# A change to a kernel

A Trainium2 kernel in raw Bass. Each change is traced through the code before it is run; then its result is given, and at the end why.

## The inputs

From the reference program:

~~~python
D_MODEL = 1024
BATCH = 1
SEQ = 256
DEPTH = 2
N_MEM = 256
RMS_EPS = 1e-6
MAX_POS_OFFSET = 1024
MASK_VALUE = -1e30
SSM_GROUPS = 32
SSM_GROUP_CH = 16
SSM_WIDTH = SSM_GROUPS * SSM_GROUP_CH
SSM_STATE = 64
MLA_HEADS = 8
MLA_Q_RANK = 512
MLA_KV_RANK = 256
MLA_NOPE = 64
MLA_ROPE = 32
MLA_V = 64
MLA_WIDTH = MLA_HEADS * MLA_V
ROPE_THETA = 10000.0
Q_BLOCK = 128
HG_HEADS = 4
HG_DK = 128
HG_DV = 128
HG_WIDTH = HG_HEADS * HG_DK
HG_CHUNK = 64
X_HEADS = 4
X_HEAD_DIM = 128
X_WIDTH = X_HEADS * X_HEAD_DIM
D_FF = -(-(8 * D_MODEL) // (3 * 256)) * 256
N_BRANCH = 3
IN_SPLITS = [SSM_WIDTH, MLA_Q_RANK, MLA_KV_RANK, MLA_ROPE,
             HG_HEADS * HG_DK, HG_HEADS * HG_DK, HG_HEADS * HG_DV, HG_HEADS * HG_DV,
             N_BRANCH * D_MODEL]
D_IN = sum(IN_SPLITS)
HEAD_DIM = 64
A_HEADS = 8
A_KV = 1
A_WINDOW = 128
A_QBLOCK = 128
B_HEADS = 8
B_KV = 2
CMP_LEN = 32
CMP_STRIDE = 16
CMP_HIDDEN = 256
SLC_LEN = 64
SLC_TOPN = 8
WIN_LEN = 512
B_QBLOCK = 128
C_HEADS = 16
def setup_inputs(seed=0):
    out = dict(first_inputs(seed))
    for name, value in second_inputs(seed + 1).items():
        if name != "x":
            out[name + "_2"] = value
    return out
def setup_inputs(seed=0):
    import zlib
    import numpy as np
    out = dict(_drawn_inputs(seed))
    spreads = {}
    factors = {'ssm_lam_re': 64.0,
     'ssm_lam_im': 3.712,
     'ssm_b_re': 5.275,
     'ssm_b_im': 5.169,
     'ssm_c_re': 5.256,
     'ssm_c_im': 5.194,
     'ssm_log_step': 3.943,
     'mla_q_norm': 8.0,
     'mla_kv_norm': 4.61,
     'norm_cross': 7.441,
     'norm_mem': 4.862,
     'b_ada_2': 8.0,
     'norm_g_2': 8.0,
     'a_sinks_2': 22.211,
     'cmp_pe_k_2': 8.0,
     'cmp_w1_k_2': 5.437,
     'cmp_w2_k_2': 5.116,
     'cmp_pe_v_2': 8.0,
     'final_g_2': 7.38}
    for name, (base, spread) in spreads.items():
        noise = np.random.default_rng([zlib.crc32(name.encode()), seed]).standard_normal(out[name].shape)
        drawn = base * np.exp(spread * noise) if base else spread * noise
        out[name] = __import__('jax').numpy.asarray(drawn.astype(out[name].dtype))
    for name, factor in factors.items():
        out[name] = (out[name] * factor).astype(out[name].dtype)
    return out
~~~

## The kernel

This version passes the check below. Parts that the changes do not touch are left out, as marked.

~~~python
from contextlib import ExitStack
import itertools
import math
import numpy as np
import concourse.bass as bass
from concourse import mybir
F32 = mybir.dt.float32
I32 = mybir.dt.int32
U8 = mybir.dt.uint8
ALU = mybir.AluOpType
ACT = mybir.ActivationFunctionType
AXX = mybir.AxisListType.X
# ... lines 13 to 79 left out
    at, cols, n = {}, [], 0
    for name, a in parts.items():
        at[name] = (n, n + a.shape[1])
# ... lines 83 to 99 left out
        self.at = {n: first + i for i, n in enumerate(names)}
# ... lines 101 to 129 left out
        self.at = {p[0]: i for i, p in enumerate(pieces)}
# ... lines 131 to 178 left out
class Attention:
    def __init__(self, units, jobs, ojobs, sems, probs, turned, stats, ident, base=0):
        self.u, self.jobs, self.ojobs = units, jobs, ojobs
        self.negmax_ready, self.rows_ready = sems
        self.probs, self.turned, self.stats, self.ident = probs, turned, stats, ident
# ... lines 184 to 188 left out
    def pe(self, nc, pe, i, between):
# ... lines 190 to 198 left out
        if 0 <= i - LAG < len(self.u):
            j = i - LAG
            u = self.u[j]
            b = self.jobs.begin(pe, f"{u['name']} turned")
# ... lines 203 to 209 left out
        if 0 <= i - LAG - 1 < len(self.u):
# ... lines 211 to 216 left out
            self.jobs.evacuated(pe, f"{u['name']} turned")
# ... lines 218 to 220 left out
            for s, v in enumerate(vs):
                n = v.shape[0]
                t0 = P if s and u["keys"][0] <= P else 0
                ins = nc.tensor.matmul(b[:, t0:S], v, self.turned[0:n, j % 2, s, t0:S],
# ... lines 225 to 227 left out
    def act(self, nc, act, i):
        if 0 <= i - LAG < len(self.u):
            j = i - LAG
            u = self.u[j]
            b = self.jobs.full(act, f"{u['name']} turned")
            n = min(P, u["keys"][0])
            ins = nc.scalar.activation(self.turned[0:n, j % 2, 0, :], b[0:n, 0:S], ACT.Copy)
            if u["keys"][1] > P:
                t0 = P if u["keys"][0] <= P else 0
                ins = nc.scalar.activation(self.turned[:, j % 2, 1, t0:S], b[:, S + t0:2 * S], ACT.Copy)
            self.jobs.release(ins, f"{u['name']} turned")
# ... lines 239 to 297 left out
PAIR_LAG = 2
class PairAttention:
    def __init__(self, units, jobs, ojobs, sems, psum, scratch, stats, ident, base=0):
        self.u, self.jobs, self.ojobs, self.psum = units, jobs, ojobs, psum
        self.negmax_ready, self.rows_ready = sems
        self.probs, self.turned = scratch
        self.stats, self.ident, self.base = stats, ident, base
        self.steps = len(units) + PAIR_LAG + 1
# ... lines 306 to 308 left out
    def row(self, i, h, t, n):
        at = 768 * (i % (PAIR_LAG + 1)) + (128 * h if t == 0 else 256 + 256 * h)
        return self.probs[:, at:at + n]
    def column(self, i, s):
        at = 768 * (i % 2) + 512 * s
        return self.turned[:, at:at + (256 if s else 512)].rearrange("p (h t) -> p h t", h=2)
    def banks(self, name):
        b = [self.jobs.at[f"{name} scores {n}"] % WORK_BANKS for n in range(2)]
        if b[1]:
            return [(self.psum[:, b[0]:b[0] + 2, :], slice(0, 2))]
        return [(self.psum[:, b[n]:b[n] + 1, :], slice(n, n + 1)) for n in range(2)]
    def bank(self, name, n):
        return self.jobs.bank(self.jobs.at[f"{name} scores {n}"] % WORK_BANKS)
    def pe(self, nc, pe, i):
        if 0 <= i - PAIR_LAG - 1 < len(self.u):
            self.outputs(nc, pe, i - PAIR_LAG - 1)
        if i < len(self.u):
            self.scores(nc, pe, (i,))
        if 0 <= i - PAIR_LAG < len(self.u):
            self.turn(nc, pe, i - PAIR_LAG)
    def outputs(self, nc, pe, j):
# ... lines 330 to 334 left out
        for s in range(len(vs)):
            self.jobs.evacuated(pe, f"{u['name']} turned {s}")
# ... lines 337 to 351 left out
        for at in range(last + 1):
# ... lines 353 to 361 left out
    def turn(self, nc, pe, j):
        u = self.u[j]
        for s in range(-(-u["keys"][1] // P)):
            b = self.jobs.begin(pe, f"{u['name']} turned {s}")
# ... lines 366 to 375 left out
    def act(self, nc, act, i):
        if 0 <= i - PAIR_LAG < len(self.u):
            self.copies(nc, act, i - PAIR_LAG)
        if i < len(self.u):
            self.exponentials(nc, act, i)
    def copies(self, nc, act, j):
        u = self.u[j]
        for s in range(-(-u["keys"][1] // P)):
            b = self.jobs.full(act, f"{u['name']} turned {s}")
# ... lines 385 to 388 left out
            self.jobs.release(ins, f"{u['name']} turned {s}")
# ... lines 390 to 403 left out
    def dve(self, nc, dve, link, i):
# ... lines 405 to 408 left out
        if 0 <= i - PAIR_LAG - 1 < len(self.u):
            self.stored(nc, dve, i - PAIR_LAG - 1)
# ... lines 411 to 466 left out
def pair_jobs(units, fill=None):
    names = []
    for i in range(len(units) + PAIR_LAG + 1):
        if i < len(units):
            names += [f"{units[i]} scores {n}" for n in range(2)]
        if 0 <= i - PAIR_LAG < len(units):
            u = units[i - PAIR_LAG]
            names += [f"{u} turned {s}" for s in range(1 if u.endswith("cmp") else 2)]
        names += [x for x in (fill or {}).get(i, []) if not x.startswith(("silu", "part"))]
    return names
def tensor_helpers(nc, pe, jobs, ojobs, ring, m):
# ... lines 478 to 487 left out
    def sum_squares_after(name, source, squares, before, summed, nth, outputs, between=None):
# ... lines 489 to 542 left out
    def ada_turned(layer, n):
        b = ojobs.begin(pe, f"ada{layer}{n} turned")
# ... lines 545 to 550 left out
def ada_store(V, dve, link, m, ojobs, layer, n):
    name = f"ada{layer}{n} turned"
# ... lines 553 to 555 left out
    at = ROWS["b_ada"][0] + 4 * n
# ... lines 557 to 574 left out
def attention_jobs(units, fill=None):
    names = []
    for i in range(len(units) + LAG + 1):
# ... lines 578 to 580 left out
        if 0 <= i - LAG < len(units):
            names.append(f"{units[i - LAG]} turned")
# ... lines 583 to 626 left out
def layer_plan(layer, before):
# ... lines 628 to 647 left out
    for _, turned, scored, fill in MLA_VISITS:
        names += [f"{MLA_UNITS[i]} turned {s}" for i in turned for s in range(2)]
# ... lines 650 to 659 left out
def layer_o_plan(layer):
    names = ["square latents", "hg out 0", "hg out 1", "ssm out 0", "ssm out 1"] + [f"mla heads{c}" for c in range(4)]
    names += ["square xc", "mem heads0", "mem heads1", "square xf"]
    return names + [f"ada{l}{n} turned" for l, n in ADA_GAP[layer]]
# ... lines 664 to 722 left out
        at, n = ROWS[name]
# ... lines 724 to 749 left out
def first_block_layer(nc, block, layer, a, m, sems, books):
# ... lines 751 to 755 left out
    sig, next_sig = sems["named"][layer], sems["named"][layer + 1]
# ... lines 757 to 804 left out
    probs, turned = m["probs"], m["turned"]
# ... lines 806 to 809 left out
        at, _ = ROWS[name]
# ... lines 811 to 877 left out
        at = down_half(half, g)
# ... lines 879 to 888 left out
    for c in range(MLA_H // 2):
        def strip(h, width, c=c):
            at = width * ((2 * c + h) % (P // width))
            return slice(at, at + width)
# ... lines 893 to 917 left out
    mem = Attention(mem_units, jobs, ojobs, att_sems, probs, turned, m["stats"], ident,
                    base=layer * UNITS + len(mla_units))
    @block.tensor
    def _(pe):
# ... lines 922 to 983 left out
        for n, part in enumerate(("re", "im")):
            b = jobs.begin(pe, f"bT {part}")
# ... lines 986 to 989 left out
        for n, part in enumerate(("re", "im")):
            b = jobs.begin(pe, f"cT {part}")
# ... lines 992 to 1043 left out
        def level_job(level):
# ... lines 1045 to 1048 left out
            for h in range(HG_H):
# ... lines 1050 to 1056 left out
                else:
                    for t, g in itertools.product(range(TT), range(2)):
                        at = slice(t * P + HALF * g, t * P + HALF * g + HALF)
                        whole = slice(h * S + at.start, h * S + at.stop)
# ... lines 1061 to 1091 left out
        def ssm_in(i):
# ... lines 1093 to 1099 left out
            for c in range(2):
                for n in range(GROUP):
                    at = slice(32 * n, 32 * n + 32)
# ... lines 1103 to 1106 left out
        def ssm_out(i):
# ... lines 1108 to 1110 left out
            for nth, (w, by, part) in enumerate(((0, 0, 0), (2, 1, 1), (1, 1, 0), (1, 0, 1))):
                for n in range(GROUP):
                    at = slice(32 * n, 32 * n + 32)
                    ins = nc.tensor.matmul(ssm_out.bank[at, (i % 2) * S:(i % 2) * S + S], cT[:, w, i, at],
                                           products[(2 * i + n // 2) % 3][by][:, n % 2, part, :],
# ... lines 1116 to 1202 left out
        for outputs, turned, scored, names in MLA_VISITS:
            for i in outputs:
                mla.outputs(nc, pe, i)
            for i in turned:
# ... lines 1207 to 1284 left out
        for part in ADA_GAP[layer]:
            ada_turned(*part)
# ... lines 1287 to 1340 left out
    def _(act):
# ... lines 1342 to 1357 left out
        if layer == 0:
# ... lines 1359 to 1361 left out
            for half in range(2):
                at = slice(half * D // 2, (half + 1) * D // 2)
# ... lines 1364 to 1373 left out
        root(rstd[:, 0:S], "square x", slice(0, S), D).then_inc(sig["root"], 1)
# ... lines 1375 to 1428 left out
        if layer == 0:
            root(rstd[:, S:2 * S], "square mem", slice(0, S), D).then_inc(sig["mem_root"], 1)
        for n in range(2):
            copy(f"hq{n}", hq[:, n * 512:(n + 1) * 512], func=ACT.Silu)
        nc.scalar.activation(c_act, col("c", 0, KT), ACT.Silu).then_inc(sig["c_silu"], 1)
# ... lines 1434 to 1465 left out
        for n in range(len(HG_STEPS)):
# ... lines 1467 to 1477 left out
            if n == 6:
                tables(0)
                root(rstd[:, 0:S], "square latents", slice(0, S), QR, ojobs)
                root(rstd[:, S:2 * S], "square latents", slice(S, 2 * S), KVR, ojobs).then_inc(sig["root"], 1)
                act.wait_ge(sig["units_made"], len(EARLY))
                nc.scalar.activation(hg, hg, ACT.Silu)
# ... lines 1484 to 1492 left out
        for n in range(2):
            root(E[1][:, n * 512:(n + 1) * 512], f"hg square {n}", slice(0, 512), P).then_inc(sig["root"], 1)
# ... lines 1495 to 1517 left out
        for _, turned, scored, _ in MLA_VISITS:
            for i in turned:
# ... lines 1520 to 1552 left out
        root(rstd[:, 0:S], "square xc", slice(0, S), D, ojobs).then_inc(sig["root"], 1)
# ... lines 1554 to 1562 left out
        root(rstd[:, 0:S], "square xf", slice(0, S), D, ojobs).then_inc(sig["root"], 1)
# ... lines 1564 to 1575 left out
        for u in range(FF_STEPS + DOWN_STEPS):
# ... lines 1577 to 1583 left out
            if u < FF_STEPS:
                act.wait_ge(sig["combined"], u + 1)
                nc.scalar.activation(whole[:, 0], whole[:, 0], ACT.Silu).then_inc(sig["gate_silu"], 1)
# ... lines 1587 to 1611 left out
    def _(dve):
# ... lines 1613 to 1671 left out
        refine("square x", 1, [(slice(0, S), rstd[:, 0:S], D)])
# ... lines 1673 to 1708 left out
        def inputs_made():
# ... lines 1710 to 1717 left out
            for c, op in enumerate((ALU.subtract, ALU.add)):
                dst = Bm[c].rearrange("p (j g h) -> p j g h", j=NPAIR, g=2)
                for g in range(2):
                    at = slice(64 * g, 64 * g + 64)
# ... lines 1722 to 1738 left out
        for h in range(HG_H):
            at = slice(h * S, (h + 1) * S)
# ... lines 1741 to 1752 left out
        if layer == 0:
            refine("square mem", 1, [(slice(0, S), rstd[:, S:2 * S], D)], signal="mem_root")
# ... lines 1755 to 1876 left out
        for n in range(len(HG_STEPS)):
# ... lines 1878 to 1918 left out
            if n == 7:
                early_store("hg d")
                refine("square latents", 2, [(slice(0, S), rstd[:, 0:S], QR),
                                             (slice(S, 2 * S), rstd[:, S:2 * S], KVR)], ojobs)
# ... lines 1923 to 1925 left out
        for t, A in enumerate((A0, A1)):
            for g in range(2):
                at = slice(HALF * g, HALF * g + HALF)
# ... lines 1929 to 1931 left out
        def hg_gate():
            for n in range(2):
                at = slice(n * 512, (n + 1) * 512)
                refine(f"hg square {n}", 3 + n, [(slice(0, 512), E[1][:, at], P)])
# ... lines 1936 to 2057 left out
        for _, turned, scored, _ in MLA_VISITS:
# ... lines 2059 to 2131 left out
        def residual(prefix, before=None):
# ... lines 2133 to 2177 left out
        refine("square xc", 5, [(slice(0, S), rstd[:, 0:S], D)], ojobs)
# ... lines 2179 to 2204 left out
        def mix_down(u, which):
            c = u - FF_STEPS
            def quarter(m_, half, g):
                w = ring.arrived(dve, f"down{c}.{g}")
                at = slice(down_half(half, g).start - 8 * g, down_half(half, g).stop - 8 * g)
# ... lines 2210 to 2240 left out
        refine("square xf", 6, [(slice(0, S), rstd[:, 0:S], D)], ojobs)
# ... lines 2242 to 2267 left out
            jobs.evacuated(dve, f"c{u}")
            b = jobs.full(dve, f"d{u}")
            jobs.release(V.tensor_tensor(whole[:, :, 0, 1, :], by_two(four), by_two(b[:, 0:S]), ALU.add), f"d{u}")
            jobs.evacuated(dve, f"d{u}")
            dve.sem_inc(sig["combined"], 1)
            if u + 1 < FF_STEPS:
                mix_ff(u + 1, (3,))
            dve.wait_ge(sig["gate_silu"], u + 1)
            link(V.tensor_tensor(ffT[:, 2 * u:2 * u + 2, :].rearrange("p m (n t) -> p m n t", n=2), whole[:, 0],
                                 whole[:, 1], ALU.mult))
            dve.sem_inc(sig["ff_ready"], 1)
            if u in (4, 8):
                mix_down_tokens(u // 4 - 1, range(4))
            if u == 9:
                mix_down_tokens(2, (0,))
            if u < 2:
                ada_store(V, dve, link, m, ojobs, *ADA_GAP[layer][u])
        mix_down_tokens(2, (1, 2, 3))
        for u in range(FF_STEPS, FF_STEPS + DOWN_STEPS):
            mix_down(u, (3,))
            c = 2 * (u - FF_STEPS)
            x = [[xT[:, c + m_, n * P:(n + 1) * P] for n in range(2)] for m_ in range(2)]
            def add(to, what):
                return V.tensor_tensor(to, to, what, ALU.add)
            dve.wait_ge(sig["parts_copied"], UNITS_AHEAD + u + 1)
            b = jobs.full(dve, f"a{u}")
            link(add(x[0][0], one[:, 0:P]))
            jobs.release(add(x[0][0], b[:, S:S + P]), f"a{u}")
            b = jobs.full(dve, f"b{u}")
            link(V.tensor_tensor(two[:, 0:P], one[:, 0:P], b[:, 0:P], ALU.add))
            jobs.release(V.tensor_tensor(four[:, 0:P], two[:, 0:P], b[:, S:S + P], ALU.add), f"b{u}")
            if u + 1 < FF_STEPS + DOWN_STEPS:
                mix_down(u + 1, (0, 1))
            jobs.evacuated(dve, f"b{u}")
            add(x[0][1], four[:, 0:P])
            link(add(x[1][1], four[:, 0:P]))
            link(add(x[1][0], two[:, 0:P]))
            b = jobs.full(dve, f"c{u}")
            add(x[1][1], b[:, 0:P])
            link(add(x[1][0], b[:, 0:P]))
            jobs.release(add(x[1][0], b[:, S:S + P]), f"c{u}")
            if u + 1 < FF_STEPS + DOWN_STEPS:
                mix_down(u + 1, (2,))
            if u == FF_STEPS + 1:
                if layer == 0:
                    params("next params", m["par"][1], next_sig["par_ready"])
                    norm_memory(later_mem, 1, next_sig["mem_normed"])
                else:
                    b = jobs.full(dve, "next params")
                    jobs.release(V.tensor_copy(m["par2"][:, 0:NROWS2], b[:, 0:NROWS2]), "next params")
                    jobs.evacuated(dve, "next params")
                    dve.sem_inc(next_sig["par_ready"], 1)
            if u == FF_STEPS + DOWN_STEPS - 1:
                add_squares(V, dve, link, next_sig["squares"], next_sig["summed"], lambda c: hT[:, 2 * c:2 * c + 2, :], 0)
                if layer:
                    add_squares(V, dve, link, next_sig["gained"], next_sig["gained_summed"], m["gained_pair"], 0)
            b = jobs.full(dve, f"d{u}")
            jobs.release(add(x[0][1], b[:, 0:P]), f"d{u}")
            for job in "acd":
                jobs.evacuated(dve, f"{job}{u}")
            dve.sem_inc(sig["down_added"], 1)
A_UNITS = [f"a{c}" for c in range(4)]
B_UNITS = [f"b{c} {branch}" for c in range(4) for branch in ("slc", "win", "cmp")]
AB_UNITS = A_UNITS + B_UNITS
# ... lines 2332 to 2339 stand in the diff
          8: ["part 0", "part 1"], 9: ["part 2"]}
SEVENS = ["V0", "Z0", "V1", "Z1"]
# ... lines 2342 to 2348 stand in the diff
SECOND_O += [f"ada1{n} turned" for n in (4, 5)] + [f"c heads{c}" for c in range(8)] + ["square 3"]
EVEN_TILES = [slice(2 * c, 2 * c + 2) for c in range(4)]
ODD_TILES = EVEN_TILES[0:3] + [slice(6, 7), slice(7, 8)]
ROWS2 = {}
for _name, _n in (("nfinal", 8), ("ng0", 8), ("ng1", 8), ("final", 8), ("pe_k", 16), ("pe_v", 16)):
    ROWS2[_name] = (sum(n for _, n in ROWS2.values()), _n)
NROWS2 = sum(n for _, n in ROWS2.values())
def second_plan():
    names = ["ada04", "square 0", "square 1", "ada05", "ada10", "qa0", "qa1", "ka"]
    names += ["kw", "va", "vw"] + pair_jobs(AB_UNITS, AB_FILL)
    names += [f"even out{c}" for c in range(4)]
    names += ["ada14", "ada15", ] + ODD_FIRST
    names += pair_jobs(C_UNITS, C_FILL)
    names += [f"odd out{c}" for c in range(5)] + [f"final{n}" for n in range(4)]
    return names
def second_pieces(a):
    out = []
    def piece(key, w, k0, kt, c0, cols, last, of=0):
        source = [w[of, k0 * P:(k0 + kt) * P, c0:c0 + cols].rearrange("(k p) n -> p k n", p=P)]
        out.append((key, source, kt, cols, last, 1))
    def wide(key, w, c0, cols, last, of=0):
        for h in range(2):
            piece(f"{key}.{h}", w, 4 * h, 4, c0, cols, last, of)
    def ada(layer, n):
        wide(f"ada{layer}{n}", a["w_ada_2"], 512 * n, 512, f"ada{layer}{n}", layer)
    for part in ADA_FIRST:
        ada(*part)
    w = a["w_in_even_2"]
    wide("qa", w, E_QA, 512, "qa1")
    wide("kva", w, E_KA, 128, "ka")
    wide("kvwg", w, E_KW, 280, "vw")
    wide("kvcs", w, E_KC, 512, "vs")
    wide("qb", w, E_QB, 512, "qb1")
    for x in "vk":
        for n in range(2):
            piece(f"w1{x}.{n}", a[f"cmp_w1_{x}_2"], 8 * n, 8, 0, CMP_H, f"hidden {x}")
    wide("zb", w, E_ZB, 512, "zb3")
    wide("za", w, E_ZA, 512, "za3")
    for n in (1, 2, 3):
        ada(1, n)
    for n in range(2):
        wide(f"even out{n}", a["w_out_even_2"], 512 * n, 512, f"even out{2 * n + 1}")
    for n in (4, 5):
        ada(1, n)
    w = a["w_in_odd_2"]
    def seven(key, w, c0):
        for h in range(2):
            piece(f"{key}.{h}", w, 4 * h, 4, c0, 512, f"{key.upper()} {'cd'[h]}")
    wide("q0", w, 0, 512, "q1")
    wide("k0", w, 1024, 512, "k1")
    seven("v0", w, 2048)
    seven("z0", w, 3072)
    wide("q1", w, 512, 512, "q3")
    wide("k1", w, 1536, 512, "k3")
    seven("v1", w, 2560)
    seven("z1", w, 3584)
    for n in range(2):
        wide(f"odd out{n}", a["w_out_odd_2"], 512 * n, 512, f"odd out{(1, 4)[n]}")
    return out
NPARAM2 = len(ROWS2)
def load_second_params(eng, a, m, param_in):
    rows = m["rows2"]
    def param(dst, src):
        eng.dma_start(dst, src).then_inc(param_in, 16)
    def row(name, src):
        at, n = ROWS2[name]
# ... lines 2415 to 2422 left out
def second_block(nc, block, a, m, sems, books, out):
# ... lines 2424 to 2427 left out
    sig = sems["named"][DEPTH]
# ... lines 2429 to 2433 left out
    probs, turned = m["probs"], m["turned"]
# ... lines 2435 to 2460 left out
    hidden = [G[:, 5552 + 256 * i:5808 + 256 * i] for i in range(2)]
# ... lines 2462 to 2467 left out
        at, _ = ROWS2[name]
# ... lines 2469 to 2477 left out
    c_out = G[:, 2048:3584].rearrange("p (k t) -> p k t", t=S)
# ... lines 2479 to 2484 left out
    def unit(name, c, q, k, masks, v, out_, store, keys=(P, S), **more):
        half = (slice(0, 64), slice(64, P))
# ... lines 2487 to 2507 left out
    for c in range(4):
        g = c // 2
        for i, (k, v) in enumerate(((kS[:, g, :], [vS[:, s, g, :] for s in range(TT)]),
# ... lines 2511 to 2515 left out
            b_units.append(unit(B_UNITS[3 * c + i], c, qb, k, masks, v, (f"b heads{c}", i == 0, i == 2), stored(4, c),
                                gate=lambda h, c=c, i=i: gl[:, :, 3 * (2 * c + h) + (i + 1) % 3],
                                wait=roped(3 + g, *(("k cmp",) if i == 2 else ())),
                                v_wait=copied(("vs", "vw", "v cmp")[i]), **more))
    c_units = [unit(C_UNITS[c], c, qO, kO[:, c, :], causal, [vO[:, s, c * P:(c + 1) * P] for s in range(TT)],
                    (f"c heads{c}", True, True), raw_store(c_out, c) if c in RAW else stored(0, c),
# ... lines 2522 to 2530 left out
    def _(sp):
        parts = halves_moved["x"] + halves_moved["mem"]
        for n in (1, 3):
            jobs.evacuated(sp, f"final{n}")
            at = slice(256 * (n - 1), 256 * (n - 1) + 512)
# ... lines 2536 to 2539 left out
    def _(pe):
# ... lines 2541 to 2551 left out
        for part in ADA_FIRST[0:2]:
            ada_turned(*part)
# ... lines 2554 to 2565 left out
        def hidden_layer(n, x):
            b = jobs.begin(pe, f"hidden {x}")
# ... lines 2568 to 2574 left out
        def hidden_turned(n, x):
            b = jobs.begin(pe, f"hidden {x} turned")
            jobs.evacuated(pe, f"hidden {x}")
            for half in range(2):
                ins = nc.tensor.matmul(b[:, 32 * half:32 * half + 32], hidden[n][:, half * P:(half + 1) * P],
                                       const("strips")[:, 0:32], start=True, stop=True)
            close(ins)
        def k_cmp():
            b = jobs.begin(pe, "k cmp")
            pe.wait_ge(sig["small_in"], 16 * 5)
            jobs.evacuated(pe, "hidden k turned")
# ... lines 2586 to 2589 left out
        def v_cmp():
            b = jobs.begin(pe, "v cmp")
            jobs.evacuated(pe, "hidden v turned")
# ... lines 2593 to 2612 left out
        def even_tile(k):
            pe.wait_ge(sig["gated"], 1) if k < 4 else ojobs.evacuated(pe, f"b heads{k - 4}")
        def odd_tile(k):
            if k in RAW:
                pe.wait_ge(sig["gated"], 3 if k >= 4 else 2)
            else:
                ojobs.evacuated(pe, f"c heads{k}")
        def ab_fill(i):
            for name in AB_FILL.get(i, []):
                n = int(name[-1]) if name[-1].isdigit() else None
                if name.startswith("silu"):
# ... lines 2624 to 2626 left out
                elif name.startswith("part ada"):
                    ada_turned(1, int(name[9]))
                elif name.startswith("part"):
# ... lines 2630 to 2638 left out
                elif name in ("hidden k", "hidden v"):
                    hidden_layer("kv".index(name[-1]), name[-1])
                elif name.startswith("hidden"):
                    hidden_turned("kv".index(name[7]), name[7])
                elif name == "k cmp":
                    k_cmp()
                elif name == "v cmp":
# ... lines 2646 to 2654 left out
        def last_output(prefix, name, before, nth, between=None):
# ... lines 2656 to 2704 left out
        for i in range(att_c.steps):
            att_c.pe(nc, pe, i)
            for name in C_FILL.get(i, []):
                if name.startswith("part"):
                    out_part("odd", int(name[-1]), range(4), odd_tile)
                elif not name.startswith("silu"):
# ... lines 2711 to 2735 left out
    def _(act):
# ... lines 2737 to 2745 left out
            r = TURNS.index(of)
            if r >= len(turn) and job == of:
                act.wait_ge(sig["turns_used"], r - len(turn) + 1)
            b = jobs.full(act, job)[:, 0:tiles * S].rearrange("p (n t) -> p n t", t=S)
            for at in range(0, rows_, 64):
                nc.scalar.activation(turn[r % len(turn)][at:at + 32, n:n + tiles, :], b[at + 32:at + 64], ACT.Copy,
                                     scale=-scale)
                nc.scalar.activation(turn[r % len(turn)][at + 32:at + 64, n:n + tiles, :], b[at:at + 32], ACT.Copy,
                                     scale=scale)
        def warm():
            link(approximate_root(nc, m["warm"], m["eps"], 1, m["eps"]))
        def square(n):
            warm()
            for c, tiles in enumerate(EVEN_TILES if n == 2 else ODD_TILES):
                jobs.evacuated(act, f"{'even' if n == 2 else 'odd'} out{c}")
                nc.scalar.activation(sq[:, tiles, :], xT[:, tiles, :], ACT.Square).then_inc(sig["squares"], 1)
            b = ojobs.full(act, f"square {n}")
            root, sums = (rstd[:, 0:S], b[:, 0:S]) if n == 2 else (token_rstd, b[:, 0:TT])
            approximate_root(nc, root, sums, D, m["eps"]).then_inc(sig["root"], 1)
        def ada_copy(layer, n, slot_before=None):
            if slot_before:
                ojobs.full(act, f"ada{slot_before} turned")
            copy(f"ada{layer}{n}", m["ada_rows"][(6 * layer + n) % ADA_SLOTS])
        def shifted(layer):
            for k in range(KT):
                act.wait_ge(sig["scaled"], KT * layer + k + 1)
                nc.scalar.activation(hT[:, k, :], hT[:, k, :], ACT.Identity,
                                     bias=ada[:, 24 * layer + k:24 * layer + k + 1]).then_inc(sig["normed"], 1)
        b = jobs.full(act, "square 0")
        approximate_root(nc, rstd[:, 0:S], b[:, 0:S], D, m["eps"]).then_inc(sig["root"], 1)
        ada_copy(*ADA_FIRST[0])
        act.wait_ge(sig["second_sum"], 1)
        approximate_root(nc, rstd[:, S:2 * S], second_sum, D, m["eps"]).then_inc(sig["root"], 1)
        ada_copy(*ADA_FIRST[1])
        shifted(0)
        ada_copy(*ADA_FIRST[2])
        for n in range(2):
            turned_pairs(f"qa{n}", f"qa{n}", scale=scale)
            copy(f"qa{n}", qa[:, 2 * n:2 * n + 2, :], scale=scale)
        turned_pairs("ka", "ka", tiles=1, rows_=64)
        b = jobs.full(act, "ka")
        nc.scalar.activation(raw[0:64, 3, :], b[0:64, 0:S], ACT.Copy)
        jobs.release(nc.scalar.activation(va_turned[64:P, :], b[64:P, 0:S], ACT.Copy), "ka")
        turned_pairs("kw", "kw", tiles=1)
        copy("kw", raw[:, 2, :], 0, S)
        b = jobs.full(act, "va").rearrange("p (t n) -> p t n", t=TT)[:, :, 0:64]
        nc.scalar.activation(vA[:, :, 0:64], b, ACT.Copy)
        jobs.release(nc.scalar.activation(vA[:, :, 64:P], b, ACT.Copy), "va")
        def copy_values(name, dst):
            b = jobs.full(act, name).rearrange("p (t n) -> p t n", t=TT)
            for t in range(TT):
                for half in range(2):
                    ins = nc.scalar.activation(dst[:, t, :, 64 * half:64 * half + 64],
                                               b[:, t, 0:P].rearrange("p (g n) -> p g n", g=2), ACT.Copy)
            if name == "vw":
                ins = nc.scalar.activation(gl, b[:, :, P:P + 24], ACT.Sigmoid)
            jobs.release(ins, name)
        copy_values("vw", vW)
        def silu(x):
            at, names = SILU[x]
            if isinstance(names, str):
                act.wait_ge(sig["seven_made"], SEVENS.index(names) + 1)
# ... lines 2808 to 2814 stand in the diff
                if name.startswith("part"):
                    continue
                if name.startswith("silu"):
                    silu(name[-1])
                elif name.startswith("ada"):
                    n = int(name[4])
                    ada_copy(1, n, {1: None, 2: None, 3: "04"}[n])
                elif name == "kvc":
                    turned_pairs("kvc", "kvc", tiles=1)
                    copy("kvc", raw[:, 0, :], 0, S, last=False)
                    copy("kvc", vc, S, S)
                elif name == "ks":
                    turned_pairs("ks", "kvc", 1, tiles=1)
                    copy("ks", raw[:, 1, :], 0, S)
                elif name == "vs":
                    copy_values("vs", vS)
                elif name.startswith("qb"):
                    turned_pairs(name, name, scale=scale)
                    copy(name, qb[:, 2 * n:2 * n + 2, :], scale=scale)
                elif name in ("hidden k", "hidden v"):
                    copy(name, hidden["kv".index(name[-1])], 0, CMP_H)
                elif name.startswith("hidden"):
                    b = jobs.full(act, name)[:, 0:64].rearrange("p (h n) -> p h n", h=2)[:, :, 0:30]
                    jobs.release(nc.scalar.activation(hid["kv".index(name[7])], b, ACT.Gelu_apprx_tanh), name)
                elif name == "k cmp":
                    copy(name, kC, 0, 30)
                elif name == "v cmp":
                    copy(name, vC, 0, 2 * P, CMP_N)
                else:
                    copy(name, z[:, n + (4 if name[1] == "b" else 0), :], 0, S)
        for i in range(att_ab.steps):
            att_ab.act(nc, act, i)
            ab_fill(i)
        square(2)
        ada_copy(1, 4, "05")
        ada_copy(1, 5, "10")
        shifted(1)
        def odd_copy(name):
            if name[0].isupper():
                key, job = name.split()
                u = SEVENS.index(key)
                if job == "a":
                    b = jobs.full(act, name)
                    if u:
                        jobs.evacuated(act, f"{SEVENS[u - 1]} b")
                    nc.scalar.activation(one, b[:, 0:S], ACT.Copy).then_inc(sig["parts_copied"], 1)
                return
            n = int(name[-1])
            turned_pairs(name, name, scale=scale if name[0] == "q" else 1.0)
            if name[0] == "q":
                copy(name, qO[:, 2 * n:2 * n + 2, :], scale=scale)
            else:
                copy(name, kO[:, 2 * n:2 * n + 2, :])
        for name in ODD_FIRST:
            odd_copy(name)
        for i in range(att_c.steps):
            att_c.act(nc, act, i)
            for name in C_FILL.get(i, []):
                if name.startswith("silu"):
                    silu(name[-1])
                elif not name.startswith("part"):
                    odd_copy(name)
# ... lines 2877 to 2880 left out
        for n in (0, 2):
            jobs.evacuated(act, f"final{n}")
            at = slice(256 * n, 256 * n + 512)
            act.dma_start(out[0, 0:P, at], o_nat[:, 0, at]).then_inc(halves_moved["x" if n == 0 else "mem"][0], 16)
    @block.vector
    def _(dve):
# ... lines 2887 to 2910 left out
        def residual(prefix, layer, before, all_tiles, after=None):
# ... lines 2912 to 2921 left out
                    after(c)
            jobs.evacuated(dve, f"{prefix}{len(all_tiles) - 1}")
        refined(0, jobs)
        r2 = m["newton"][:, 0:S]
        link(V.tensor_tensor(r2, rstd[:, 0:S], rstd[:, 0:S], ALU.mult))
        b = jobs.full(dve, "square 1")
        jobs.release(V.tensor_tensor(second_sum, b[:, 0:S], r2, ALU.mult), "square 1")
        jobs.evacuated(dve, "square 1")
        dve.sem_inc(sig["second_sum"], 1)
        dve.wait_ge(sig["root"], 2)
        link(refine_root(V, link, second_sum, rstd[:, S:2 * S], r2, D))
        link(V.tensor_tensor(r2, rstd[:, 0:S], rstd[:, S:2 * S], ALU.mult))
        modulated(r2, both)
        scaled(lambda k: col("nfinal", k), xT, sig["x_normed"], rstd[:, 0:S])
        def rope(name, x, rows_=P):
            n, sw = x.shape[1], turn[TURNS.index(name) % len(turn)]
            jobs.evacuated(dve, "ks" if name == "kvc" else name)
            cs, sn = (const(c)[0:rows_].unsqueeze(1).broadcast_to([rows_, n, S]) for c in ("cos2", "sin2"))
            V.tensor_tensor(x, x, cs, ALU.mult)
            link(V.tensor_tensor(sw[0:rows_, 0:n, :], sw[0:rows_, 0:n, :], sn, ALU.mult))
            link(V.tensor_tensor(x, x, sw[0:rows_, 0:n, :], ALU.add))
            dve.sem_inc(sig["turns_used"], 1)
        def both_halves(dst, src):
            for half in range(2):
                at = slice(64 * half, 64 * half + 64)
                for g in range(2):
                    ins = V.tensor_copy(dst[at, g, :], src[64 * g:64 * g + 64, :])
            link(ins)
        def roped():
            dve.sem_inc(sig["rope_done"], 1)
        def windows(n):
            jobs.evacuated(dve, "kvc")
            src = (raw[:, 0, :], vc)[n]
            for g in range(2):
                V.tensor_copy(KK[n][0:64, g, :], src[64 * g:64 * g + 64, :])
                ins = V.tensor_copy(KK[n][64:P, g, 0:S - 1], src[64 * g:64 * g + 64, 1:S])
            link(V.memset(KK[n][64:P, :, S - 1:S], 0.0))
            v = KK[n].rearrange("p g (c m two) -> p m g c two", m=8, two=2)
            V.memset(U[n][:, :, 2 * CMP_N:32], 0.0)
            for mh in range(2):
                pe_ = col("pe_k" if n == 0 else "pe_v", 8 * mh, 8).unsqueeze(2).unsqueeze(3)
                to = U[n][:, 8 * mh:8 * mh + 8, 0:2 * CMP_N].rearrange("p m (g c) -> p m g c", g=2)
                ins = V.tensor_tensor(to, v[:, :, :, mh:mh + CMP_N, 0],
                                      pe_.broadcast_to([P, 8, 2, CMP_N]), ALU.add)
            ins.then_inc(sig["windows"], 1)
        def gated(dst, src, silus, *stores):
            for name in stores:
                ojobs.evacuated(dve, name)
            dve.wait_ge(sig["silu"], silus)
            V.tensor_tensor(dst, dst, src, ALU.mult).then_inc(sig["gated"], 1)
        for c in range(2):
            rope(f"qa{c}", qa[:, 2 * c:2 * c + 2, :])
        rope("ka", raw[0:64, 3:4, :], 64)
        for half in range(2):
            ins = V.tensor_copy(kA[64 * half:64 * half + 64, :], raw[0:64, 3, :])
        link(ins)
        roped()
        dve.wait_ge(sig["small_in"], 16 * 5)
        link(V.tensor_scalar(minus_sinks, sinks, -1.0, None, ALU.mult))
        for part in ADA_FIRST:
            ada_store(V, dve, link, m, ojobs, *part)
        rope("kw", raw[:, 2:3, :])
        both_halves(kW, raw[:, 2, :])
# ... lines 2985 to 2990 stand in the diff
            if i == 2:
                rope("kvc", raw[:, 0:2, :])
                windows(0)
                both_halves(kS, raw[:, 1, :])
                jobs.evacuated(dve, "vw")
                roped()
            if i in (3, 8):
                c = (3, 8).index(i)
                rope(f"qb{c}", qb[:, 2 * c:2 * c + 2, :])
# ... lines 3000 to 3006 stand in the diff
            if i == 18:
                ada_store(V, dve, link, m, ojobs, 1, 3)
                gains(1)
        dve.wait_ge(sig["x_normed"], KT)
        residual("even out", 0, 4, EVEN_TILES)
        def mix_weights(u, which):
            if u == len(SEVENS):
                return
            key = SEVENS[u].lower()
            split = "p k (m g n) -> p k g m n" if key[0] == "v" else "p k (g m n) -> p k g m n"
            w = [ring.arrived(dve, f"{key}.{h}").rearrange(split, g=2, m=2) for h in range(2)]
            q = [[w[half][:, :, :, m_, :] for half in range(2)] for m_ in range(2)]
            for i in which:
                x, y, op = ((q[1][0], q[1][1], ALU.add), (sums[0], q[0][0], ALU.subtract),
                            (q[0][0], q[1][0], ALU.subtract), (q[0][1], sums[1], ALU.subtract))[i]
                link(V.tensor_tensor(sums[i], x, y, op))
                dve.sem_inc(sig["weights_mixed"], 1)
        def mix_tokens():
            t = [[hT[:, 4 * half:4 * half + 4, n * P:(n + 1) * P] for n in range(2)] for half in range(2)]
            dve.wait_ge(sig["normed"], 2 * KT)
            for i, (x, y) in enumerate(((t[0][1], t[0][0]), (t[1][1], mixed[0]), (t[1][1], t[0][1]),
                                        (t[1][0], mixed[1]))):
                link(V.tensor_tensor(mixed[i], x, y, ALU.subtract))
                dve.sem_inc(sig["tokens_mixed"], 1)
        def by_two(x):
            return x.rearrange("p (g t) -> p g t", g=2)
        def seven_store(name):
            key, job = name.split()
            u, h = SEVENS.index(key), int(key[1])
            if key[0] == "V":
                def to(m_, n):
                    return by_two(vO[:, n, 512 * h + 256 * m_:512 * h + 256 * m_ + 256])
            else:
                whole = {"Q": qO, "K": kO, "Z": z}[key[0]][:, 4 * h:4 * h + 4, :]
                def to(m_, n):
                    return whole.rearrange("p (g m) (n t) -> p g m n t", m=2, n=2)[:, :, m_, n, :]
            b = jobs.full(dve, name)
            first, second = b[:, 0:S], b[:, S:2 * S]
            if job == "a":
                dve.wait_ge(sig["parts_copied"], u + 1)
                jobs.release(V.tensor_tensor(to(0, 0), by_two(one), by_two(second), ALU.add), name)
            elif job == "b":
                link(V.tensor_tensor(two, one, first, ALU.add))
                jobs.release(V.tensor_tensor(four, two, second, ALU.add), name)
                mix_weights(u + 1, (0, 1))
                jobs.evacuated(dve, name)
            elif job == "c":
                V.tensor_tensor(to(1, 1), by_two(four), by_two(first), ALU.add)
                link(V.tensor_tensor(three, two, first, ALU.add))
                jobs.release(V.tensor_tensor(to(1, 0), by_two(three), by_two(second), ALU.add), name)
                mix_weights(u + 1, (2,))
            else:
                jobs.release(V.tensor_tensor(to(0, 1), by_two(four), by_two(first), ALU.add), name)
                for x in "acd":
                    jobs.evacuated(dve, f"{key} {x}")
                dve.sem_inc(sig["seven_made"], 1)
                mix_weights(u + 1, (3,))
        refined(2, ojobs)
        modulated(rstd[:, 0:S], gs[:, 8:16])
        mix_tokens()
        mix_weights(0, range(4))
        rope("q0", qO[:, 0:2, :])
        rope("k0", kO[:, 0:2, :])
        roped()
        for name in ODD_FIRST:
            if name[0].isupper():
                seven_store(name)
        for n in (4, 5):
# ... lines 3075 to 3086 stand in the diff
            for name in C_FILL.get(i, []):
# ... lines 3088 to 3096 stand in the diff
        ojobs.release(refine_root(V, link, b[:, 0:TT], token_rstd, token_scratch, D), "square 3")
        ojobs.evacuated(dve, "square 3")
        dve.sem_inc(sig["token_rstd"], 1)
        for n in (1, 3):
            b = jobs.full(dve, f"final{n}")
            jobs.release(V.tensor_scalar(o_nat[:, 1, 256 * (n - 1):256 * (n - 1) + 512], b, token_rstd[:, 1:2], None,
                                         ALU.mult), f"final{n}")
def load_weights(nc, block, a, m, sems, ring):
    first, second = sems["named"][0], sems["named"][DEPTH]
    half_const = CONST_AT["ones"][1]
    @block.sync
    def _(sp):
        def put(dst, src, signal):
            sp.dma_start(dst, src).then_inc(signal, 16)
        def input_in(name, dst):
            for half in range(2):
                at = slice(half * D // 2, (half + 1) * D // 2)
                put(dst[:, :, at], a[name][0, :, at].rearrange("(t p) n -> p t n", p=P),
                    sems["shared"]["halves_moved"][name][half])
        def masks_in():
            ring.landed_first(sp)
            put(m["const_tile"][:, half_const:], a["c_const"][:, half_const:], first["tables_in"])
        def tables_in():
            load_raw(sp, 0, a, m, first["raw_in"])
            put(m["vm"][:, :, :].rearrange("p t n -> p (t n)")[:, 0:HALF * len(LEVELS)], a["c_levels"],
                first["tables_in"])
            put(m["kv"][:, 0, :].bitcast(I32), a["positions"][0].partition_broadcast(P), first["tables_in"])
            load_second_params(sp, a, m, second["rows_in"])
        def next_layer():
            sp.wait_ge(first["hg_gated"], 1)
            load_rows(sp, 1, a, m, sems["named"][1]["rows_in"])
            load_raw(sp, 1, a, m, sems["named"][1]["raw_in"])
        def small_params():
            put(m["sinks"], a["a_sinks_2"][0].partition_broadcast(P), second["small_in"])
            for n, x in enumerate("kv"):
                for half in range(2):
                    put(m["w2"][n][:, :, 64 * half:64 * half + 64],
                        a[f"cmp_w2_{x}_2"][0].rearrange("(h p) n -> p h n", p=P), second["small_in"])
        put(m["const_tile"][:, 0:half_const], a["c_const"][:, 0:half_const], first["ident_in"])
        input_in("x", m["QK"][:, 0:2048].rearrange("p (t n) -> p t n", t=TT))
        load_rows(sp, 0, a, m, first["rows_in"])
        summed = {f"{layer} down{c}.{g}": (sems["named"][layer]["weights_mixed"],
                                                4 * (UNITS_AHEAD + FF_STEPS + c + 1))
                  for layer in range(DEPTH) for c in range(DOWN_STEPS) for g in range(3)}
        ring.load(sp, {"0 hq.0": masks_in, "0 kv.0": tables_in, "0 glu gate.0": next_layer, "2 qb.0": small_params},
                  FIRST_PIECES, summed)
def build(nc, a, out):
    with ExitStack() as ctx:
        def sb(name, shape, dt=F32):
            return ctx.enter_context(nc.sbuf_tensor(name, shape, dt))
        def sem(name):
            return ctx.enter_context(nc.semaphore(name))
        m = {}
        m["const_tile"] = sb("const", [P, NCONST])[:, :]
        m["levels"] = sb("levels", [P, HALF * len(LEVELS)], U8)[:, :]
        m["reset"] = sb("reset", [P, 4 * (CHUNK + 1)])[:, :]
        m["const"] = lambda name: m["const_tile"][:, CONST_AT[name][0]:CONST_AT[name][1]]
        m["ring"] = sb("ring", [P, RING, 2048])
        for name in ("xT", "hT", "memT"):
            m[name] = sb(name, [P, KT, S])[:, :, :]
        m["G"] = sb("G", [P, 6176])
        m["QK"] = sb("QK", [P, 4096])
        m["SCR"] = sb("SCR", [P, 5120])
# ... lines 3160 to 3177 left out
        m["pair_scratch"] = (m["SCR"][:, 2560:2560 + 768 * (PAIR_LAG + 1)], m["SCR"][:, 512:2048])
        m["probs"] = m["SCR"][:, 2048:2048 + 512 * PROBS].rearrange("p (r t k) -> p r t k", r=PROBS, t=TT)
        m["turned"] = m["SCR"][:, 512:1536].rearrange("p (r s t) -> p r s t", r=2, s=TT)
# ... lines 3181 to 3214 left out
        books, pieces, before, o_before = [], [], 0, 0
# ... lines 3216 to 3231 left out
    out, before = [], 0
# ... lines 3233 to 3259 left out
~~~

## The check

Each version is built for the chip and then run in the instruction-level simulator with its race detector on. The run must end, and the outputs must be finite and agree with the reference within bounds. A version can fail by a data race, a semaphore race, a deadlock, NaN or inf, wrong values, a read of memory that it has not written, or a refusal by the build. The simulator fills memory that was never written with NaN and refuses most reads of bytes that still belong to an earlier tile. The race detector takes semaphore waits and drains, with what follows from them, as order. Queue order serves between TensorE's matmuls and transposes, except in the row-tile case below; on another engine it does not order a compute instruction's write after an earlier compute instruction's read, whatever the distance. It also counts as data races, when nothing orders them, two engines on one PSUM bank and 32-partition quadrant, reads included; two matmuls from different row tiles of one tiling mode into one bank and quadrant; and two Pool instructions in which different Q7 cores both read or both write the same 16 partitions, the cores being counted from each operand's start partition. A wait on an engine's compute instruction covers its earlier compute instructions. Most reads of SBUF or PSUM bytes last written under another tensor's name are refused, padding included.

## Change 1, to the kernel above

~~~diff
--- before.py
+++ after.py
@@ -2332,8 +2332,8 @@
 C_UNITS = [f"c{c}" for c in range(8)]
 AB_FILL = {0: ["kvc"], 1: ["ks"], 2: ["vs", "qb0"], 3: ["qb1", "hidden v", "hidden k"],
            4: ["zb0", "hidden v turned", "hidden k turned"], 5: ["zb1", "k cmp", "v cmp"], 6: ["zb2"],
-           7: ["zb3", "silu b"], 8: ["za0"], 9: ["za1"], 10: ["ada11"], 11: ["za2"], 12: ["part ada11", "ada12"],
-           13: ["za3", "silu a"], 14: ["ada13"], 15: ["part ada12"], 16: ["part 0"], 17: ["part 1"],
+           7: ["za0", "silu b"], 8: ["za1"], 9: ["za2"], 10: ["ada11"], 11: ["za3", "silu a"],
+           12: ["part ada11", "ada12"], 13: ["zb3"], 14: ["ada13"], 15: ["part ada12", "silu e"], 16: ["part 0"], 17: ["part 1"],
            18: ["part ada13", "part 2"]}
 C_FILL = {0: ["q1", "k1"], 1: ["Z0 a", "Z0 b"], 2: ["q2", "k2"], 3: ["Z0 c", "Z0 d", "silu c"], 4: ["q3", "k3"],
           5: ["V1 a", "V1 b"], 6: ["V1 c", "V1 d", "Z1 a"], 7: ["Z1 b", "Z1 c", "Z1 d", "silu d"],
@@ -2342,7 +2342,8 @@
 RAW = {0: 0, 4: 4, 5: 5}
 ODD_FIRST = ["q0", "k0", "V0 a", "V0 b", "V0 c", "V0 d"]
 TURNS = ["qa0", "qa1", "ka", "kw", "kvc", "qb0", "qb1"] + [f"{x}{n}" for n in range(4) for x in "qk"]
-SILU = {"a": (0, ["za0", "za1", "za2", "za3"]), "b": (4, ["zb0", "zb1", "zb2", "zb3"]), "c": (0, "Z0"), "d": (4, "Z1")}
+SILU = {"a": (slice(0, 4), ["za0", "za1", "za2", "za3"]), "b": (slice(4, 7), ["zb0", "zb1", "zb2"]),
+        "e": (slice(7, 8), ["zb3"]), "c": (slice(0, 4), "Z0"), "d": (slice(4, 8), "Z1")}
 ADA_FIRST = [(0, 4), (0, 5), (1, 0)]
 SECOND_O = [f"ada{l}{n} turned" for l, n in ADA_FIRST] + [f"a heads{c}" for c in range(4)]
 SECOND_O += ["b heads0", "b heads1", "ada11 turned", "b heads2", "ada12 turned", "b heads3", "ada13 turned", "square 2"]
@@ -2808,7 +2809,7 @@
             else:
                 for name in names:
                     jobs.evacuated(act, name)
-            nc.scalar.activation(z[:, at:at + 4, :], z[:, at:at + 4, :], ACT.Silu).then_inc(sig["silu"], 1)
+            nc.scalar.activation(z[:, at, :], z[:, at, :], ACT.Silu).then_inc(sig["silu"], 1)
         def ab_fill(i):
             for name in AB_FILL.get(i, []):
                 n = int(name[-1]) if name[-1].isdigit() else None
@@ -2985,6 +2986,8 @@
         for i in range(att_ab.steps):
             if i == 6 + PAIR_LAG + 1:
                 dve.wait_ge(sig["silu"], 1)
+            if i == 15 + PAIR_LAG + 1:
+                dve.wait_ge(sig["silu"], 3)
             att_ab.dve(nc, dve, link, i)
             if i == 1:
                 windows(1)
@@ -3000,7 +3003,7 @@
                 roped()
             if i == 13:
                 ada_store(V, dve, link, m, ojobs, 1, 1)
-            if i == 14:
+            if i == 13:
                 gated(z[:, 0:4, :], a_out, 2, *(f"a heads{c}" for c in range(4)))
             if i == 16:
                 ada_store(V, dve, link, m, ojobs, 1, 2)
@@ -3075,12 +3078,12 @@
             ada_store(V, dve, link, m, ojobs, 1, n)
         for i in range(att_c.steps):
             if i == 1 + PAIR_LAG + 1:
-                dve.wait_ge(sig["silu"], 3)
+                dve.wait_ge(sig["silu"], 4)
             if i == 6 + PAIR_LAG + 1:
-                dve.wait_ge(sig["silu"], 4)
+                dve.wait_ge(sig["silu"], 5)
             att_c.dve(nc, dve, link, i)
-            if i in (1, 3, 5):
-                n = (i + 1) // 2
+            if i in (0, 2, 4):
+                n = i // 2 + 1
                 rope(f"q{n}", qO[:, 2 * n:2 * n + 2, :])
                 rope(f"k{n}", kO[:, 2 * n:2 * n + 2, :])
                 roped()
@@ -3088,9 +3091,9 @@
                 if name[0].isupper():
                     seven_store(name)
             if i == 5:
-                gated(z[:, 0, :], c_out[:, 0, :], 3, "c heads0")
+                gated(z[:, 0, :], c_out[:, 0, :], 4, "c heads0")
             if i == 8:
-                gated(z[:, 4:6, :], c_out[:, 4:6, :], 4, "c heads4", "c heads5")
+                gated(z[:, 4:6, :], c_out[:, 4:6, :], 5, "c heads4", "c heads5")
         residual("odd out", 1, 8, ODD_TILES, final_gains)
         b = ojobs.full(dve, "square 3")
         dve.wait_ge(sig["root"], 4)
~~~

### Trace

**Step 1. Inventory, in diff order.**
- `AB_FILL`: za0, za1, za2, za3 move to steps 7, 8, 9, 11; zb3 moves from 7 to 13; `silu a` moves to 11; a new `silu e` stands at 15. This touches work-bank jobs, z tiles and ring pieces.
- `SILU`: slices replace start numbers; b covers z tiles 4..6, e covers tile 7.
- `silu()`: it indexes `z[:, at, :]`.
- Vector, AB loop: a new wait for silu 3 at i == 18; `gated` on z[0:4] moves from 14 to 13.
- Vector, C loop: the silu thresholds 3 and 4 become 4 and 5; ropes q1..q3 and k1..k3 move from steps 1, 3, 5 to 0, 2, 4.

**Step 2. Job numbering.** `pair_jobs` drops only names that start with silu or part. The old fill had one real job in each of steps 7..13: zb3, za0, za1, ada11, za2, ada12, za3. The new one has za0, za1, za2, ada11, za3, ada12, zb3, again one per step. Every score pair keeps its number, hence its bank and the split in `banks`. Each exchanged job is copied out by ACT through the same final `copy`. The ojobs parts keep steps 12 and 15. The numbering is unmoved.

**Step 3. Silu counts in AB.** ACT increments in the order b (step 7), a (11), e (15), c (C step 3), d (C step 7): values 1 to 5.
- B unit `3*c + i` stands at 4 + 3c + i; its last branch is at 6, 9, 12, 15 and is stored three steps later: 9, 12, 15, 18.
- At 9 the wait for 1 covers tiles 4, 5, 6, filled by zb0..zb2 in steps 4, 5, 6.
- Could b3's store reach tile 7 before its silu? The store runs inside `att_ab.dve` at 18, and `if i == 15 + PAIR_LAG + 1` gives 18, waiting for 3 just before it. `steps` is 19, so i = 18 exists. That closes it.
- `silu e` first waits `jobs.evacuated(act, "zb3")`, whose copy is in step 13 of the same engine. The old `silu a` looked back five steps in the same way.

**Step 4. The a gate at 13.** `gated(..., 2, ...)` needs b and a, done in ACT steps 7 and 11. za0..za3 are copied in 7, 8, 9, 11, and at 11 the list puts za3 before `silu a`. The a heads are stored at 3..6, and `ojobs.evacuated` waits for them. Neither ACT step depends on Vector passing 13. Tensor uses the result behind `wait_ge(sig["gated"], 1)`, first for part 0 at 16. `ada_store(1, 1)` is the neighbour and works on `ada11 turned`. Its inner lines are left out, but its step is unchanged.

**Step 5. Can the ring starve?** This is the serious question: zb is loaded before za, yet its last user zb3 now comes at 13, and ada12 is needed at 12. Numbering the second block's pieces from 0: w1k 18, 19; zb 20, 21; za 22, 23; ada11 24, 25; ada12 26, 27; ada13 28, 29; even out 30..33. With R slots, piece 27 needs the slot of 27 - R. R = 6 or 7 lands on zb (21 or 20), free only after zb3 at 13: Tensor would wait at 12 for ever. R = 8 lands on 19, free since step 3. The value of `RING` is left out.

**Step 6. A bound on R from printed code that passes.** Continuing: ada14 34, ada15 36, q0 38, k0 40, v0 42, z0 44, q1 46, k1 48, v1 50, 51. Vector's `seven_store("Z0 b")` at C step 1 runs `mix_weights(2, (0, 1))`, which waits for both v1.0 and v1.1. Piece 51 needs the slot of 51 - R. z0.0 (44) ends with "Z0 c" and z0.1 with "Z0 d", both at step 3.
- With R = 7, Vector at step 1 would wait for Tensor's Z0 c. Before that come c2 scores 0 and 1, two turned, q2, k2, c3 scores 0 and 1, two turned: ten work jobs over at most eight PSUM banks.
- The reused bank of the c2 scores is free only after the unit's exponential, which waits for Vector's maximum in step 2. That is a cycle. R = 6 is stuck likewise on piece 50.

The earlier version ends its run, so R is at least 8. This part of the code is unchanged.

**Step 7. Ring with R at least 8.** Pieces 24..27 reuse slots of 19 or lower: clear by step 3. ada13 (28, 29) at step 14 waits at most for zb, released at 13. Even out0 (30, 31) at 16 reuses za or earlier, free after 11. Release order need not be monotone: q0 already ends with "q1", after v0's "V0 d". Thus a later piece with an earlier last job is nothing new. The fear from step 5 falls.

**Step 8. Life of inputs and z tiles.** hT was last read by za3 at 13; now by zb3 at 13. Its rewrite follows the even outputs, later in Tensor's order. Could an earlier za write hit something under z? The layout lines of z are left out. The rotation buffers `turn` cannot share with it, since odd z stores and ropes coexist in the C loop. `hidden` is G[5552:6064], last read by its turn at step 4. No printed use of tiles 0..3 lies at 7 to 13.

**Step 9. Ropes in C.** i = 0, 2, 4 gives n = 1, 2, 3. At 0 the rope waits for q1 and k1, which Tensor issues in fill 0 and ACT copies after `att_c.act(0)`. That needs the maximum from `att_c.dve(0)`, issued before the rope. At 2: Tensor has scores 2, turned 0, q2, k2; ACT has copies 0, exponential 2, then the copies. At 4: outputs 1, scores 4, turned 2, q3, k3. Nothing there waits for a later Vector step; Z0 c and d of step 3 are stored in Vector's step 3.
- ACT's `turns_used` wait for q1 is r = 9: threshold 10 - len(turn), with nine ropes already counted after k0. For k1 it is 11 - len(turn), at most 10, met by q1's rope.
- Units 2, 4, 6 need q1, q2, q3 roped: now earlier, in the same `rope_done` order.
- The moved reads of `turn` follow `jobs.evacuated(dve, name)`. No buffer becomes live earlier, as ACT's writes keep their steps.

**Step 10. Silu thresholds in C.** Unit 1 is stored at 4, behind 4 from `silu c` at ACT step 3. Unit 6 is stored at 9, behind 5 from step 7. The gates at 5 and 8 ask for 4 and 5. SILU c and d keep their tiles as slices, and `isinstance(names, str)` still parts the cases. The operands stay SBUF fp32 with partitions in dim 0; a one-tile slice is legal.

**Step 11. Weighing.** The riskiest points are slot release for ada12.1 behind zb3, closed by the bound R ≥ 8 that `mix_weights(u + 1, (0, 1))` imposes, and the new access to tile 7, closed by `dve.wait_ge(sig["silu"], 3)`. No fault remains in the printed lines; the hidden z layout and ring class leave some doubt. The forecast is a pass.

Verdict before the run: it passes the check (chance of passing: 86 in 100).

### Result

The version passed the check. It also gave the right result on a Trainium2 chip.

## Why change 1 passed

A near version deadlocked:

~~~text
DeadlockException: Deadlock detected!
simulate(): machine quiescent with 13 timeline(s) still parked — deadlock:
  Core 0: ACT waits for DVE, DVE waits for ACT.
  Core 0: ACT is stuck at I-13999 (Activation, kernel.py:400): negmax_ready (Sem121) is 31 and must be >= 32. DVE I-14637 (TensorScalarPtr, kernel.py:435) would add 1, but comes 5 instructions after I-14630, where DVE is stuck; 8 more instructions would add to it.
  Core 0: DVE is stuck at I-14630 (EventSemaphore, just before kernel.py:417): silu_2 (Sem252) is 2 and must be >= 3. ACT I-14005 (Activation, kernel.py:2812) would add 1, but comes 6 instructions after I-13999, where ACT is stuck; 2 more instructions would add to it.
[cut]
~~~

From that version to this one:

~~~diff
--- before.py
+++ after.py
@@ -2332,6 +2332,6 @@
 C_UNITS = [f"c{c}" for c in range(8)]
 AB_FILL = {0: ["kvc"], 1: ["ks"], 2: ["vs", "qb0"], 3: ["qb1", "hidden v", "hidden k"],
-           4: ["zb0", "hidden v turned", "hidden k turned"], 5: ["zb1", "k cmp", "v cmp"], 6: ["za0"],
-           7: ["za1", "silu b"], 8: ["za2"], 9: ["za3"], 10: ["ada11", "silu a"], 11: ["zb2"],
+           4: ["zb0", "hidden v turned", "hidden k turned"], 5: ["zb1", "k cmp", "v cmp"], 6: ["zb2"],
+           7: ["za0", "silu b"], 8: ["za1"], 9: ["za2"], 10: ["ada11"], 11: ["za3", "silu a"],
            12: ["part ada11", "ada12"], 13: ["zb3"], 14: ["ada13"], 15: ["part ada12", "silu e"], 16: ["part 0"], 17: ["part 1"],
            18: ["part ada13", "part 2"]}
@@ -2343,6 +2343,6 @@
 ODD_FIRST = ["q0", "k0", "V0 a", "V0 b", "V0 c", "V0 d"]
 TURNS = ["qa0", "qa1", "ka", "kw", "kvc", "qb0", "qb1"] + [f"{x}{n}" for n in range(4) for x in "qk"]
-SILU = {"a": (slice(0, 4), ["za0", "za1", "za2", "za3"]), "b": (slice(4, 6), ["zb0", "zb1"]),
-        "e": (slice(6, 8), ["zb2", "zb3"]), "c": (slice(0, 4), "Z0"), "d": (slice(4, 8), "Z1")}
+SILU = {"a": (slice(0, 4), ["za0", "za1", "za2", "za3"]), "b": (slice(4, 7), ["zb0", "zb1", "zb2"]),
+        "e": (slice(7, 8), ["zb3"]), "c": (slice(0, 4), "Z0"), "d": (slice(4, 8), "Z1")}
 ADA_FIRST = [(0, 4), (0, 5), (1, 0)]
 SECOND_O = [f"ada{l}{n} turned" for l, n in ADA_FIRST] + [f"a heads{c}" for c in range(4)]
@@ -2987,5 +2987,5 @@
             if i == 6 + PAIR_LAG + 1:
                 dve.wait_ge(sig["silu"], 1)
-            if i == 12 + PAIR_LAG + 1:
+            if i == 15 + PAIR_LAG + 1:
                 dve.wait_ge(sig["silu"], 3)
             att_ab.dve(nc, dve, link, i)
~~~

The easiest place to break was the added `dve.wait_ge(sig["silu"], 3)`. `silu e` is issued by ACT in step 15, after `att_ab.act(15)`, and unit 15's exponentials there need the maxima that Vector makes in `att_ab.dve` at 15. `AB_UNITS` has 16 units, so unit 15 is real.

The near version waited at `i == 12 + PAIR_LAG + 1`, which is 15, just before that call. Its message shows the cycle: ACT needs `negmax_ready` at 32 and has 31, while DVE is parked with `silu_2` at 2, needing 3. ACT's Activation at kernel.py:2812, likely `silu e`, comes 6 instructions behind.

That early wait followed from its split: `e` covered `slice(6, 8)`, and tile 6 is needed when unit 12 is stored at 15. Here zb2 is in step 6 and `b` covers `slice(4, 7)`, so `e` holds only tile 7, first needed by unit 15's store at 18. `if i == 15 + PAIR_LAG + 1` waits there, after Vector has issued step 15's maxima. The wait is early enough for the store and late enough for ACT.

The deciding rule comes from the code: each engine runs its own queue in order, so a wait must not precede work that its signaller needs. The message confirms it.

The trace in hindsight. Step 3 decided it, by placing the wait at 18 before the first use of tile 7. It tested only whether the store could overtake `silu e`; it never asked whether ACT can reach `silu e` before Vector's step 18, the side on which the near version failed. It can, needing Vector only through step 15.

Step 8 is false in "No printed use of tiles 0..3 lies at 7 to 13": the za copies use them at 7, 8, 9 and 11, `silu a` at 11 and `gated` at 13. Step 7 is too wide in "reuses za or earlier, free after 11": with nine or ten slots piece 30 takes a zb slot, free only after zb3 at 13, which is still before step 16.

Steps 5 to 7 rest on the unprinted `RING` and ring class; the piece numbers recount correctly. Step 8 rests on the unprinted layout. The pass settles both doubts for the simulator, and the chip run gave right results.

To carry over. When an activation is issued later and a wait for it is added to another engine's pipelined loop, check both sides: the wait must precede the first use, and must come after every step of the waiting engine that the signaller needs first.
